# A change to a kernel

A Trainium2 kernel in Tile. Each change is traced through the code before it is run; then its result is given, and at the end why.

## The inputs

From the reference program:

~~~python
D_MODEL = 1024
BATCH = 1
SEQ = 1024
DEPTH = 1
CTX_LEN = 256
GRID_W = 64
CHUNK = 128
ROWS_PER_CHUNK = CHUNK // GRID_W
MIX_W = D_MODEL
S5_W = D_MODEL // 4
GM_W = MIX_W - S5_W
GM_HEAD_DIM = 128
GM_HEADS = GM_W // GM_HEAD_DIM
S5_GROUP = 16
S5_GROUPS = S5_W // S5_GROUP
S5_STATE = 64
IN_COLS = S5_W + 2 * GM_W
N_EXPERTS = 16
CAPACITY_FACTOR = 2
D_FF = 2816
ALPHA = (2.0 * DEPTH) ** 0.25
BETA = (8.0 * DEPTH) ** -0.25
LN_EPS = 1e-6
kernel_name = 'hybrid_gmlp_s5_ecmoe_prefix_dit_block'
_first_inputs = setup_inputs
_narrow_inputs = setup_inputs
~~~

The reference program's inputs, by name, type and shape:

~~~text
x: float32 [1, 1024, 1024]
c: float32 [1, 1024]
ctx: float32 [1, 256, 1024]
c_ctx: float32 [1024]
w_ada: float32 [1, 1024, 6144]
b_ada: float32 [1, 6144]
w_in: float32 [1, 1024, 1792]
gm_ws: float32 [1, 6, 128, 128]
gm_bs: float32 [1, 6, 128]
s5_a_re: float32 [1, 2, 16, 64]
s5_a_im: float32 [1, 2, 16, 64]
s5_log_step: float32 [1, 2, 16]
s5_b_re: float32 [1, 2, 16, 64, 16]
s5_b_im: float32 [1, 2, 16, 64, 16]
s5_c_re: float32 [1, 2, 16, 16, 64]
s5_c_im: float32 [1, 2, 16, 16, 64]
s5_d: float32 [1, 16, 16]
s5_w_glu: float32 [1, 256, 256]
s5_b_glu: float32 [1, 256]
w_out: float32 [1, 1024, 1024]
ln1_g: float32 [1, 1024]
ln1_b: float32 [1, 1024]
w_router: float32 [1, 1024, 16]
moe_w_gate: float32 [1, 16, 1024, 2816]
moe_w_up: float32 [1, 16, 1024, 2816]
moe_w_down: float32 [1, 16, 2816, 1024]
ln2_g: float32 [1, 1024]
ln2_b: float32 [1, 1024]
~~~

## The kernel

This version passes the check below.

~~~python
import math
from contextlib import ExitStack
import concourse.bass as bass
import concourse.tile as tile
from concourse import mybir
from concourse._compat import with_exitstack
F32 = mybir.dt.float32
F32R = mybir.dt.float32r
BF = mybir.dt.bfloat16
I32 = mybir.dt.int32
AF = mybir.ActivationFunctionType
OP = mybir.AluOpType
PSUM = bass.MemoryType.PSUM
D = 1024
SEQ = 1024
NT = SEQ // 128
E = 16
DFF = 2816
ALPHA = 2.0 ** 0.25
LN_EPS = 1e-6
MAGIC = 12582912.0
PI = math.pi
PPE = 33
RAW_A = 2
RAW_B = 6
HB = 4
AHEAD = 2
SMALL = [("ident", 128), ("combo", 130), ("before", 128), ("cc", 16), ("b_ada", 48), ("gm_bs", 6), ("b_glu", 2),
         ("w_router", 128), ("dcol", 16), ("tidx", 8), ("pidx", 1), ("slots", 128)]
def bc(ap, shape):
    return ap.to_broadcast(shape)
class S5:
    def __init__(self, nc, pool, psum, psum_tr, ident, par, dcol):
        self.nc, self.p, self.ps, self.ptr = nc, pool, psum, psum_tr
        self.ident, self.par, self.dcol = ident, par, dcol
    def t(self, name, *shape, tag=None, bufs=None):
        kw = {}
        if bufs:
            kw["bufs"] = bufs
        return self.p.tile([128, *shape], F32, name=name, tag=tag or name, **kw)
    def exp(self, out, x, w):
        nc, v = self.nc, self.nc.vector
        xc, n, r, p = w[:, 0], w[:, 1], w[:, 2], w[:, 3]
        v.tensor_scalar(xc, x, -88.0, 88.3, op0=OP.max, op1=OP.min)
        v.tensor_scalar(n, xc, 1.4426950408889634, MAGIC, op0=OP.mult, op1=OP.add)
        v.tensor_scalar(n, n, -MAGIC, None, op0=OP.add)
        v.scalar_tensor_tensor(r, n, -0.693359375, xc, op0=OP.mult, op1=OP.add)
        v.scalar_tensor_tensor(r, n, 2.12194440e-4, r, op0=OP.mult, op1=OP.add)
        v.tensor_scalar(p, r, 1.0 / 5040, None, op0=OP.mult)
        for k in (720, 120, 24, 6, 2, 1):
            v.scalar_tensor_tensor(p, p, 1.0 / k, r, op0=OP.add, op1=OP.mult)
        e = w[:, 4].bitcast(I32)
        v.tensor_scalar(e, n, 127.0, 8388608.0, op0=OP.add, op1=OP.mult)
        v.scalar_tensor_tensor(out, p, 1.0, w[:, 4], op0=OP.add, op1=OP.mult)
    def cmul(self, o, a, b, t):
        v = self.nc.vector
        v.tensor_tensor(t[0], a[0], b[0], OP.mult)
        v.tensor_tensor(t[1], a[1], b[1], OP.mult)
        v.tensor_tensor(t[2], a[0], b[1], OP.mult)
        v.tensor_tensor(t[3], a[1], b[0], OP.mult)
        v.tensor_tensor(o[0], t[0], t[1], OP.subtract)
        v.tensor_tensor(o[1], t[2], t[3], OP.add)
    def powers(self, out, base, n, t, sq):
        v = self.nc.vector
        v.memset(out[0][:, :, 0:1], 1.0)
        v.memset(out[1][:, :, 0:1], 0.0)
        v.tensor_copy(out[0][:, :, 1:2], base[0])
        v.tensor_copy(out[1][:, :, 1:2], base[1])
        k, i, cur = 2, 0, base
        while k < n:
            nxt = (sq[0][:, :, i:i + 1], sq[1][:, :, i:i + 1])
            self.cmul(nxt, cur, cur, [x[:, :, 0:1] for x in t])
            m = min(k, n - k)
            self.cmul([o[:, :, k:k + m] for o in out], [o[:, :, 0:m] for o in out],
                      [bc(x, [128, 16, m]) for x in nxt], [x[:, :, 0:m] for x in t])
            cur, k, i = nxt, k + m, i + 1
        return cur
    def flip(self, out, src, n, order):
        for c in range(2):
            o = out[c].rearrange("p (q d r) k -> p q d r k", q=4, d=2)
            s = src[c].rearrange("p (q d r) k -> p q d r k", q=4, d=2)
            for d in range(2):
                x = s[:, :, d, :, 0:n]
                self.nc.vector.tensor_copy(o[:, :, d], x if order[d] > 0 else x[:, :, :, ::-1])
    def params(self, small):
        nc, v = self.nc, self.nc.vector
        par = small.tile([128, 560], F32, name="s5par")
        nc.sync.dma_start(par, self.par[:, 0:560])
        pc = self.t("pc", 512)
        nc.sync.dma_start(pc, self.par[:, 560:1072])
        ar, ai, ls = par[:, 0:16], par[:, 16:32], par[:, 32:48]
        br = par[:, 48:304].rearrange("p (c h) -> p c h", h=16)
        bi = par[:, 304:560].rearrange("p (c h) -> p c h", h=16)
        self.cr = pc[:, 0:256].rearrange("p (c h) -> p c h", h=16)
        self.ci = pc[:, 256:512].rearrange("p (c h) -> p c h", h=16)
        w = small.tile([128, 24, 16], F32, name="s5w")
        step, rho, th, m = w[:, 5], w[:, 6], w[:, 7], w[:, 8]
        self.exp(step, ls, w)
        v.tensor_tensor(rho, ar, step, OP.mult)
        v.tensor_tensor(th, ai, step, OP.mult)
        self.exp(m, rho, w)
        n, r, a = w[:, 9], w[:, 10], w[:, 11]
        v.tensor_scalar(n, th, 1.0 / (2 * PI), MAGIC, op0=OP.mult, op1=OP.add)
        v.tensor_scalar(n, n, -MAGIC, None, op0=OP.add)
        c1 = 6.28125
        c2 = round((2 * PI - c1) * 2 ** 20) / 2.0 ** 20
        c3 = 2 * PI - c1 - c2
        v.scalar_tensor_tensor(r, n, -c1, th, op0=OP.mult, op1=OP.add)
        v.scalar_tensor_tensor(r, n, -c2, r, op0=OP.mult, op1=OP.add)
        v.scalar_tensor_tensor(r, n, -c3, r, op0=OP.mult, op1=OP.add)
        v.tensor_scalar(r, r, -3.1415925, 3.1415925, op0=OP.max, op1=OP.min)
        v.scalar_tensor_tensor(a, r, -1.0, r, op0=OP.mult, op1=OP.max)
        v.tensor_scalar(a, a, -1.0, PI / 2, op0=OP.mult, op1=OP.add)
        cs = (w[:, 12], w[:, 13])
        nc.scalar.activation(cs[1], r, AF.Sin)
        nc.scalar.activation(cs[0], a, AF.Sin)
        lam = (w[:, 14], w[:, 15])
        v.tensor_tensor(lam[0], m, cs[0], OP.mult)
        v.tensor_tensor(lam[1], m, cs[1], OP.mult)
        inv, x, y, lm = w[:, 16], w[:, 17], w[:, 18], w[:, 19]
        v.tensor_tensor(x, ar, ar, OP.mult)
        v.tensor_tensor(y, ai, ai, OP.mult)
        v.tensor_tensor(x, x, y, OP.add)
        v.reciprocal(inv, x)
        v.tensor_scalar(lm, lam[0], -1.0, None, op0=OP.add)
        fr, fi = w[:, 20], w[:, 21]
        v.tensor_tensor(x, lm, ar, OP.mult)
        v.tensor_tensor(y, lam[1], ai, OP.mult)
        v.tensor_tensor(x, x, y, OP.add)
        v.tensor_tensor(fr, x, inv, OP.mult)
        v.tensor_tensor(x, lam[1], ar, OP.mult)
        v.tensor_tensor(y, lm, ai, OP.mult)
        v.tensor_tensor(x, x, y, OP.subtract)
        v.tensor_tensor(fi, x, inv, OP.mult)
        self.bb = (self.t("bbr", 16, 16), self.t("bbi", 16, 16))
        self.bbn = self.t("bbn", 16, 16)
        t4 = [small.tile([128, 16, 16], F32, name=f"s5t{i}") for i in range(4)]
        self.cmul(self.bb, (bc(fr[:, :, None], [128, 16, 16]), bc(fi[:, :, None], [128, 16, 16])), (br, bi), t4)
        v.tensor_scalar(self.bbn, self.bb[1], -1.0, None, op0=OP.mult)
        self.r8 = self.t("r8", 16)
        v.tensor_tensor(x, m, m, OP.mult)
        v.tensor_tensor(x, x, x, OP.mult)
        v.tensor_tensor(self.r8, x, x, OP.mult)
        pw = [small.tile([128, 16, 16], F32, name=f"s5p{i}") for i in range(2)]
        sq = [small.tile([128, 16, 4], F32, name=f"s5q{i}") for i in range(2)]
        self.powers(pw, [x[:, :, None] for x in lam], 9, t4, sq)
        self.pa = [self.t(f"pa{i}", 16, 9) for i in range(2)]
        self.pb = [self.t(f"pb{i}", 16, 8) for i in range(2)]
        self.flip(self.pa, pw, 9, (1, -1))
        self.flip(self.pb, pw, 8, (-1, 1))
        t1 = [x[:, :, 0:1] for x in t4]
        ph = [w[:, 22][:, :, None], w[:, 23][:, :, None]]
        c0 = [x[:, :, None] for x in cs]
        self.cmul(ph, c0, c0, t1)
        self.cmul(c0, ph, ph, t1)
        self.cmul(ph, c0, c0, t1)
        v.tensor_tensor(x, w[:, 22], w[:, 22], OP.mult)
        v.tensor_tensor(y, w[:, 23], w[:, 23], OP.mult)
        v.tensor_tensor(x, x, y, OP.add)
        v.tensor_scalar(x, x, -0.5, 1.5, op0=OP.mult, op1=OP.add)
        for c in range(2):
            v.tensor_tensor(w[:, 22 + c], w[:, 22 + c], x, OP.mult)
        w8 = self.powers(pw, ph, 16, t4, sq)
        self.eb = [self.t(f"eb{i}", 16, 16) for i in range(2)]
        self.flip(self.eb, pw, 16, (1, -1))
        w16 = [x[:, :, 3:4] for x in sq]
        self.cmul(w16, w8, w8, t1)
        b16 = [w[:, 12 + c][:, :, None] for c in range(2)]
        for c in range(2):
            v.tensor_copy(b16[c], w16[c])
        self.powers(pw, b16, 10, t4, sq)
        self.ea = [self.t(f"ea{i}", 16, 10) for i in range(2)]
        self.flip(self.ea, pw, 10, (1, -1))
    def tmps(self, *shape):
        n = 1
        for s in shape:
            n *= s
        r = []
        for i in range(2):
            x = self.t(f"tmp{i}", 640, tag=f"tmp{i}")[:, 0:n]
            if len(shape) == 3:
                x = x.rearrange("p (a b c) -> p a b c", a=shape[0], b=shape[1])
            elif len(shape) == 2:
                x = x.rearrange("p (a b) -> p a b", a=shape[0])
            r.append(x)
        return r
    def cmul2(self, o, a, b, t, conj=False):
        v = self.nc.vector
        v.tensor_tensor(t[0], a[0], b[0], OP.mult)
        v.tensor_tensor(t[1], a[1], b[1], OP.mult)
        yield
        v.tensor_tensor(o[0], t[0], t[1], OP.add if conj else OP.subtract)
        v.tensor_tensor(t[0], a[0], b[1], OP.mult)
        yield
        v.tensor_tensor(t[1], a[1], b[0], OP.mult)
        v.tensor_tensor(o[1], t[0], t[1], OP.subtract if conj else OP.add)
        yield
    def lift_b(self, q):
        c = slice(4 * q, 4 * q + 4)
        sh = [128, 4, 8, 16]
        bl = [self.t(f"bl{i}", 4, 8, 16, tag=f"bp{i}") for i in range(2)]
        yield from self.cmul2(bl, [bc(x[:, c, :, None], sh) for x in self.pb], [bc(x[:, c, None, :], sh) for x in self.bb],
                   self.tmps(4, 8, 16))
        yield
        self.blT = [self.t(f"blT{i}", 4, 128) for i in range(2)]
        for i in range(2):
            ps = self.ptr()
            for k in range(4):
                self.nc.tensor.transpose(ps[:, k * 128:(k + 1) * 128], bl[i][:, k].rearrange("p j h -> p (j h)"),
                                         self.ident)
            self.nc.scalar.activation(self.blT[i].rearrange("p c x -> p (c x)"), ps, AF.Copy)
    def lift_c(self, q):
        c = slice(4 * q, 4 * q + 4)
        sh = [128, 4, 9, 16]
        self.cx = [self.t(f"cx{i}", 4, 9, 16) for i in range(2)]
        yield from self.cmul2(self.cx, [bc(x[:, c, :, None], sh) for x in self.pa],
                   [bc(x[:, c, None, :], sh) for x in (self.cr, self.ci)], self.tmps(4, 9, 16))
    def phasors(self, q):
        c = slice(4 * q, 4 * q + 4)
        sh = [128, 4, 10, 16]
        e = [self.t(f"e{i}", 4, 160) for i in range(2)]
        yield from self.cmul2([x.rearrange("p c (a b) -> p c a b", a=10) for x in e],
                   [bc(x[:, c, :, None], sh) for x in self.ea], [bc(x[:, c, None, :], sh) for x in self.eb],
                   self.tmps(4, 10, 16))
        self.e = e
    def toeplitz(self, q, dma):
        nc, v = self.nc, self.nc.vector
        yield
        t0 = self.t("t0", 2, 2, 15, 16)
        for gp in range(2):
            ps = self.ptr()
            rows = slice(gp * 64, gp * 64 + 64)
            for d in range(2):
                for r in range(2):
                    cc = d * 2 + r
                    for i, bb in enumerate((self.bb[0], self.bbn)):
                        nc.tensor.matmul(ps[0:16, cc * 128:(cc + 1) * 128], bb[rows, 4 * q + cc, :],
                                         self.cx[i][rows, cc, d:d + 8, :].rearrange("p b h -> p (b h)"),
                                         start=(i == 0), stop=(i == 1))
            x = ps.rearrange("p (d r b h) -> p d r b h", d=2, r=2, b=8)[0:16]
            o = t0[0:16, :, gp]
            nc.scalar.activation(o[:, :, 7:15, :], x[:, 0], AF.Copy)
            nc.scalar.activation(o[:, :, 0:7, :], x[:, 1, :, 0:7], AF.Copy)
            v.tensor_tensor(o[:, :, 7, :], o[:, :, 7, :], x[:, 1, :, 7], OP.add)
        yield
        t0 = t0.rearrange("p r g b h -> p (r g) b h")
        for g in range(4):
            v.scalar_tensor_tensor(t0[0:16, g, 7, :], self.ident[0:16, 0:16],
                                   self.dcol[0:16, 4 * q + g:4 * q + g + 1], t0[0:16, g, 7, :],
                                   op0=OP.mult, op1=OP.add)
        self.T = self.t("T", 4, 128)
        for j in range(8):
            dma(self.T[j * 16:(j + 1) * 16],
                t0[0:16].rearrange("p g b h -> p g (b h)")[:, :, (7 - j) * 16:(7 - j) * 16 + 128])
    def drive(self, q, u, mm):
        nc, v = self.nc, self.nc.vector
        self.z = [self.t(f"z{i}", 4, 160) for i in range(2)]
        for d in range(2):
            ps = []
            for i in range(2):
                p = mm()
                ps.append(p[:, 0:320].rearrange("p (r n) -> p r n", r=2))
                for r in range(2):
                    for gp in range(2):
                        rows = slice(gp * 64, gp * 64 + 64)
                        g = 4 * q + 2 * r + gp
                        w = self.blT[i][:, d * 2 + r, rows]
                        if d == 0:
                            nc.tensor.matmul(p[rows, r * 160:r * 160 + 160], w, u[:, g, :], start=True, stop=True)
                        else:
                            nc.tensor.matmul(p[rows, r * 160:r * 160 + 128], w, u[:, g, 32:160], start=True,
                                             stop=True)
                            nc.tensor.matmul(p[rows, r * 160 + 128:r * 160 + 160], w, u[:, g, 0:32], start=True,
                                             stop=True)
            c = slice(2 * d, 2 * d + 2)
            yield
            yield from self.cmul2([x[:, c] for x in self.z], [x[:, c] for x in self.e], ps, self.tmps(2, 160), conj=True)
    def scan(self, q):
        v = self.nc.vector
        for i in range(2):
            for c in range(4):
                z = self.z[i][:, c]
                if c >= 2:
                    z = z[:, ::-1]
                if c % 2 == 0:
                    yield
                v.tensor_tensor_scan(z, bc(self.r8[:, 4 * q + c:4 * q + c + 1], [128, 160]), z, 0.0, OP.mult, OP.add)
        self.P = [self.t(f"P{i}", 4, 128, tag=f"bp{i}") for i in range(2)]
        for d in range(2):
            c = slice(2 * d, 2 * d + 2)
            n = slice(31, 159) if d == 0 else slice(1, 129)
            er, ei = (x[:, c, n] for x in self.e)
            zr, zi = (x[:, c, n] for x in self.z)
            t = self.tmps(2, 128)
            yield
            v.tensor_tensor(t[0], er, zr, OP.mult)
            v.tensor_tensor(t[1], ei, zi, OP.mult)
            v.tensor_tensor(self.P[0][:, c], t[0], t[1], OP.subtract)
            yield
            v.tensor_tensor(t[0], er, zi, OP.mult)
            v.tensor_tensor(t[1], ei, zr, OP.mult)
            v.scalar_tensor_tensor(self.P[1][:, c], t[0], -1.0, t[1], op0=OP.mult, op1=OP.subtract)
    def read(self, q, u, mm):
        nc = self.nc
        out = []
        for gp in range(2):
            ps = mm()
            rows = slice(gp * 64, gp * 64 + 64)
            for r in range(2):
                g = 2 * r + gp
                o = ps[:, r * 128:(r + 1) * 128]
                nc.tensor.matmul(o, u[:, 4 * q + g, 32:160], self.T[:, g, :], start=True, stop=False)
                for d in range(2):
                    cc = d * 2 + r
                    for i in range(2):
                        nc.tensor.matmul(o, self.P[i][rows, cc, :],
                                         self.cx[i][rows, cc, 1 - d:9 - d, :].rearrange("p b h -> p (b h)"),
                                         start=False, stop=(d == 1 and i == 1))
            out.append(ps[:, 0:256].rearrange("p (r i h) -> p r i h", r=2, i=8))
        return out
@with_exitstack
def block_kernel(ctx: ExitStack, tc: tile.TileContext, a: dict, out: bass.AP):
    nc = tc.nc
    v, act, pe, pool = nc.vector, nc.scalar, nc.tensor, nc.gpsimd
    dram = ctx.enter_context(tc.tile_pool(name="dram", bufs=1, space=bass.MemoryType.DRAM))
    K = ctx.enter_context(tc.tile_pool(name="consts", bufs=1))
    RAW = ctx.enter_context(tc.tile_pool(name="raw", bufs=1))
    ps = ctx.enter_context(tc.tile_pool(name="psum", bufs=1, space=PSUM))
    ctx.enter_context(tc.manual_schedule())
    def mm():
        return ps.tile([128, 512], F32, name="mm", bufs=4)
    def trp():
        return ps.tile([128, 512], F32, name="tr", bufs=2)
    def acp():
        return ps.tile([128, 512], F32, name="ac", bufs=2)
    x_d = a["x"].rearrange("(t p) d -> t p d", p=128)
    mix_d = dram.tile([NT, 128, 768], F32, name="mix_d")
    n2_d = dram.tile([SEQ, D], F32, name="n2_d")
    acc_d = dram.tile([SEQ, D], F32, name="acc_d")
    src = [a["w_ada"][i] for i in range(8)] + [a["w_in"][i] for i in range(7)]
    src += [a["w_ada"][i] for i in range(8, 16)]
    src += [a["w_out"][i] for i in range(4)]
    src += [a["w_ada"][i] for i in range(16, 24)]
    n_pre = len(src)
    src += [a["w_moe"][i] for i in range(E * PPE)]
    raw = {}
    state = {"next": 0, "extra": None}
    def load_next():
        i = state["next"]
        if i >= len(src):
            return
        j = i - n_pre
        if i < 8:
            t = T_.tile([128, 2048], F32, name="rawa", bufs=8)
        elif state["extra"] is not None and j >= RAW_A and j % (RAW_A + RAW_B) >= RAW_A:
            t = state["extra"].tile([128, 2048], F32, name="rawx", bufs=RAW_B)
        else:
            t = RAW.tile([128, 2048], F32, name="raw", bufs=RAW_A)
        nc.sync.dma_start(t, src[i])
        raw[i] = t
        state["next"] = i + 1
    sp = K.tile([128, a["small"].shape[1]], F32, name="sp")
    nc.sync.dma_start(sp, a["small"])
    off = {}
    o = 0
    for name, w in SMALL:
        off[name] = sp[:, o:o + w]
        o += w
    ident, combo, before = off["ident"], off["combo"], off["before"]
    bcol = off["b_ada"].rearrange("p (c o) -> p c o", o=1)
    w_r = off["w_router"].rearrange("p (k e) -> p k e", e=E)
    mhalf = K.tile([128, 8], F32, name="mhalf")
    v.memset(mhalf, -0.5)
    def stats(x, st, mv, rstd):
        n = x.shape[1] // 512
        for i in range(n):
            v.bn_stats(st[:, i], x[:, i * 512:(i + 1) * 512])
        v.bn_aggr(mv, st)
        pool.tensor_scalar(rstd, mv[:, 1:2], LN_EPS, None, op0=OP.add)
        pool.tensor_tensor(rstd, rstd, mhalf[:, 0:1], OP.pow)
    def open_pool(name, side=None):
        c = tc.tile_pool(name=name, bufs=1, side=side) if side else tc.tile_pool(name=name, bufs=1)
        return c, c.__enter__()
    def close(c):
        c.__exit__(None, None, None)
    def row_stats(x):
        st = K.tile([128, 2, 6], F32, name="st", bufs=3)
        mv = K.tile([128, 2], F32, name="mv", bufs=3)
        rstd = K.tile([128, 1], F32, name="rstd", bufs=3)
        stats(x, st, mv, rstd)
        return mv, rstd
    pa, A_ = open_pool("s5", "right")
    pt, T_ = open_pool("ada")
    for _ in range(8):
        load_next()
    s_t = K.tile([128, 8, 32], F32, name="s_t")
    v.memset(s_t, 0.0)
    act.activation(s_t[:, :, 0:2], off["cc"].rearrange("p (k c) -> p k c", c=2), AF.Silu)
    s5 = S5(nc, A_, acp, trp, ident, a["s5par"], off["dcol"])
    psm, sm = open_pool("s5small", "right")
    s5.params(sm)
    close(psm)
    mod1 = K.tile([128, 16, 2], F32, name="mod1")
    mod2 = K.tile([128, 16], F32, name="mod2")
    def ada_piece(i, p):
        t = raw[i].rearrange("p (k n) -> p k n", k=8)
        for r in range(2):
            for c in range(4):
                k = 2 * c + r
                pe.matmul(p[32 * c:32 * c + 32], s_t[:, k, :], t[:, k, :], start=(r == 0), stop=(r == 1),
                          tile_position=(0, 32 * c))
    def ada_pair(i, pl):
        p = mm()
        ada_piece(i, p[:, 0:256])
        ada_piece(i + 1, p[:, 256:512])
        rows = pl.tile([128, 512], F32, name="arow", bufs=2)
        act.activation(rows, p, AF.Copy)
        return rows
    cols1 = acp()
    for i in range(0, 8, 2):
        rows = ada_pair(i, T_)
        for c in range(4):
            k = 2 * i + c
            pe.matmul(cols1[:, 2 * k:2 * k + 2], rows[:, c * 128:(c + 1) * 128], combo[:, 0:2], start=True, stop=True)
    c1 = cols1[:, 0:32].rearrange("p (c o) -> p c o", o=2)
    v.tensor_tensor(mod1, c1, bc(bcol[:, 0:16], [128, 16, 2]), OP.add)
    v.tensor_scalar(mod1[:, 8:16], mod1[:, 8:16], 1.0, None, op0=OP.add)
    close(pt)
    pw, W_ = open_pool("workA")
    p0, A0 = open_pool("phaseA")
    for _ in range(RAW_A):
        load_next()
    xmH = A0.tile([128, 8, SEQ], F32R, name="xmH")
    xmL = A0.tile([128, 8, SEQ], F32R, name="xmL")
    zk = A_.tile([128, 8, 256], F32, name="zk")
    U = A_.tile([128, 16, 160], F32, name="U")
    def conv_w(i):
        h = A0.tile([128, 8, 256], F32R, name="wh", bufs=2)
        l = A0.tile([128, 8, 256], F32R, name="wl", bufs=2)
        t = raw[i].rearrange("p (k n) -> p k n", k=8)
        act.activation(h, t, AF.Copy)
        v.tensor_tensor(l, t, h.bitcast(F32), OP.subtract)
        load_next()
        return h, l
    def prep(src_ap, mod, hi, lo):
        xt = W_.tile([128, D], F32, name="xt", bufs=2)
        nc.sync.dma_start(xt, src_ap)
        mv, rstd = row_stats(xt)
        v.tensor_scalar(xt, xt, mv[:, 0:1], rstd, op0=OP.subtract, op1=OP.mult)
        for half in range(2):
            p = trp()
            for c in range(4):
                k = 4 * half + c
                pe.transpose(p[:, c * 128:(c + 1) * 128], xt[:, k * 128:(k + 1) * 128], ident)
            t = W_.tile([128, 4, 128], F32, name="xmt", bufs=2)
            for c in range(4):
                k = 4 * half + c
                act.activation(t[:, c], p[:, c * 128:(c + 1) * 128], AF.Identity, scale=mod[:, 8 + k:9 + k],
                               bias=mod[:, k:k + 1])
            s = slice(4 * half, 4 * half + 4)
            act.activation(hi[:, s], t, AF.Copy)
            v.tensor_tensor(lo[:, s], t, hi[:, s].bitcast(F32), OP.subtract)
    def proj(p, xh, xl, w):
        for k in range(8):
            pe.matmul(p, xh[:, k], w[0][:, k], start=(k == 0), stop=False)
            pe.matmul(p, xh[:, k], w[1][:, k], start=False, stop=False)
            pe.matmul(p, xl[:, k], w[0][:, k], start=False, stop=(k == 7))
    wc = conv_w(8)
    zc = zk
    pend = []
    def z_s5(xh, xl, dst):
        p = mm()
        proj(p[:, 0:256], xh, xl, wc)
        z = W_.tile([128, 256], F32, name="zs5", bufs=2)
        act.activation(z, p[:, 0:256], AF.Copy)
        act.dma_start(dst, z)
    for t in range(2):
        s = slice((6 + t) * 128, (7 + t) * 128)
        ch, cl = xmH[:, :, s], xmL[:, :, s]
        prep(a["ctx"][t * 128:(t + 1) * 128], mod1[:, :, 1], ch, cl)
        z_s5(ch, cl, zc[t * 16:(t + 1) * 16])
    def by_group(q, n):
        t = W_.tile([128, 4, 8, 16], F32, name="zt", bufs=1)
        act.activation(t[0:n], zk.rearrange("p j (g h) -> p g j h", h=16)[0:n, 4 * q:4 * q + 4], AF.Copy)
        return t.rearrange("p g j h -> p g (j h)")
    p = trp()
    for q in range(4):
        t = by_group(q, 32)
        for g in range(4):
            c = 4 * q + g
            pe.transpose(p[:, c * 32:(c + 1) * 32], t[0:32, g], ident[0:32, 0:32])
    act.activation(U[:, :, 0:32], p.rearrange("p (g c) -> p g c", g=16), AF.Copy)
    for t in range(NT):
        s = slice(t * 128, (t + 1) * 128)
        prep(x_d[t], mod1[:, :, 0], xmH[:, :, s], xmL[:, :, s])
        z_s5(xmH[:, :, s], xmL[:, :, s], zk[t * 16:(t + 1) * 16])
    yk = []
    def s5_flow():
        for q in range(4):
            zt = by_group(q, 128)
            p = trp()
            for g in range(4):
                pe.transpose(p[:, g * 128:(g + 1) * 128], zt[:, g], ident)
            act.activation(U[:, 4 * q:4 * q + 4, 32:160], p.rearrange("p (g c) -> p g c", g=4), AF.Copy)
            yield
        yk.append(A_.tile([128, 8, 256], F32, name="yk", tag="zk"))
        for q in range(4):
            yield from s5.lift_b(q)
            yield from s5.lift_c(q)
            yield from s5.phasors(q)
            yield from s5.toeplitz(q, nc.sync.dma_start)
            yield from s5.drive(q, U, acp)
            yield from s5.scan(q)
            yield
            r = s5.read(q, U, acp)
            for gp in range(2):
                o = yk[0].rearrange("p i (g h) -> p g i h", g=16)[:, 4 * q + gp:4 * q + 4:2]
                act.activation(o, r[gp], AF.Gelu_apprx_tanh)
            yield
    flow = s5_flow()
    def pull(n):
        for _ in range(n):
            next(flow, None)
    ws = W_.tile([128, 6, 128], F32, name="ws")
    nc.sync.dma_start(ws, a["gm_ws"])
    live = {}
    def head_a(h, t):
        s = slice(t * 128, (t + 1) * 128)
        p = mm()
        proj(p[:, 0:256], xmH[:, :, s], xmL[:, :, s], wc)
        uv = W_.tile([128, 256], F32, name="uv", bufs=4)
        act.activation(uv, p[:, 0:256], AF.Gelu_apprx_tanh)
        st = W_.tile([128, 1, 6], F32, name="hst", bufs=4)
        mv = W_.tile([128, 2], F32, name="hmv", bufs=4)
        rstd = W_.tile([128, 1], F32, name="hrstd", bufs=4)
        v.bn_stats(st[:, 0], uv[:, 128:256])
        v.bn_aggr(mv, st)
        pool.tensor_scalar(rstd, mv[:, 1:2], LN_EPS, None, op0=OP.add)
        pool.tensor_tensor(rstd, rstd, mhalf[:, 0:1], OP.pow)
        v.tensor_scalar(uv[:, 128:256], uv[:, 128:256], mv[:, 0:1], rstd, op0=OP.subtract, op1=OP.mult)
        live[h, t] = uv
    def head_b(h, t):
        uv = live.pop((h, t))
        p = mm()
        pe.matmul(p[:, 0:128], ws[:, h, :], uv[:, 128:256], start=True, stop=True)
        m = W_.tile([128, 128], F32, name="mixu", bufs=4)
        v.scalar_tensor_tensor(m, p[:, 0:128], off["gm_bs"][:, h:h + 1], uv[:, 0:128], op0=OP.add, op1=OP.mult)
        nc.sync.dma_start(mix_d[t, :, h * 128:(h + 1) * 128], m)
    def ada_row(i, half, row, pl):
        rows = ada_pair(i, pl)
        load_next()
        load_next()
        p = trp()
        pe.matmul(p, combo[:, 2:130], rows, start=True, stop=True)
        s = slice(512 * half, 512 * half + 512)
        v.tensor_tensor(row[:, s], p, row[:, s], OP.add)
    def ada_cols(i, j, pl):
        rows = ada_pair(i, pl)
        load_next()
        load_next()
        p = trp()
        for c in range(4):
            pe.matmul(p[:, 2 * c:2 * c + 2], rows[:, c * 128:(c + 1) * 128], combo[:, 0:2], start=True, stop=True)
        v.tensor_tensor(mod2[:, j:j + 4, None], p[:, 0:8].rearrange("p (c o) -> p c o", o=2)[:, :, 0:1],
                        bcol[:, 24 + j:28 + j], OP.add)
        if j >= 8:
            v.tensor_scalar(mod2[:, j:j + 4], mod2[:, j:j + 4], 1.0, None, op0=OP.add)
    units = [(h, t) for h in range(6) for t in range(NT)]
    wn = conv_w(9)
    for i, (h, t) in enumerate(units):
        if t == 0:
            wc = wn
        if t == 3 and h + 1 < 6:
            wn = conv_w(10 + h)
        head_a(h, t)
        pull(3)
        if i >= 2:
            head_b(*units[i - 2])
    for u in units[-2:]:
        head_b(*u)
    close(p0)
    close(pw)
    pb1, B1 = open_pool("phaseB1")
    g1row = B1.tile([128, D], F32, name="g1row")
    nc.sync.dma_start(g1row, bc(a["b_ada"][0:1, 2048:3072], [128, D]))
    ada_row(15, 0, g1row, B1)
    ada_row(17, 1, g1row, B1)
    ada_cols(19, 0, B1)
    ada_cols(21, 4, B1)
    for _ in flow:
        pass
    wglu = B1.tile([128, 2, 256], F32, name="wglu")
    nc.sync.dma_start(wglu, a["w_glu"])
    gT = A_.tile([128, 2, SEQ], F32, name="gT", tag="U")
    for ch in range(2):
        for b in range(2):
            p = trp()
            for c in range(4):
                pe.transpose(p[:, c * 128:(c + 1) * 128], yk[0][:, 4 * b + c, ch * 128:(ch + 1) * 128], ident)
            o = gT[:, ch].rearrange("p (k i) -> p i k", i=8)[:, 4 * b:4 * b + 4]
            act.activation(o, p.rearrange("p (i k) -> p i k", i=4), AF.Copy)
    sH = B1.tile([128, 2, SEQ], F32R, name="sH", bufs=1)
    sL = B1.tile([128, 2, SEQ], F32R, name="sL", bufs=1)
    for b in range(2):
        for ch in range(2):
            p = mm()
            s = slice(512 * b, 512 * b + 512)
            for k in range(2):
                pe.matmul(p, wglu[:, k, ch * 128:(ch + 1) * 128], gT[:, k, s], start=(k == 0), stop=(k == 1))
            sg = B1.tile([128, 512], F32, name="sg", bufs=2)
            act.activation(sg, p, AF.Sigmoid, bias=off["b_glu"][:, ch:ch + 1], scale=1.0)
            v.tensor_tensor(sg, sg, gT[:, ch, s], OP.mult)
            act.activation(sH[:, ch, s], sg, AF.Copy)
            v.tensor_tensor(sL[:, ch, s], sg, sH[:, ch, s].bitcast(F32), OP.subtract)
    close(pa)
    pb2, B_ = open_pool("phaseB2")
    woH = B1.tile([128, 8, D], F32R, name="woH")
    woL = B1.tile([128, 8, D], F32R, name="woL")
    for i in range(4):
        t = raw[23 + i].rearrange("p (k n) -> p k n", k=2)
        s = slice(2 * i, 2 * i + 2)
        act.activation(woH[:, s], t, AF.Copy)
        v.tensor_tensor(woL[:, s], t, woH[:, s].bitcast(F32), OP.subtract)
        load_next()
    ada_cols(27, 8, B1)
    ada_cols(29, 12, B1)
    l1g = B_.tile([128, D], F32, name="l1g")
    l1b = B_.tile([128, D], F32, name="l1b")
    nc.sync.dma_start(l1g, bc(a["lnrows"][0:1], [128, D]))
    nc.sync.dma_start(l1b, bc(a["lnrows"][1:2], [128, D]))
    lg = K.tile([128, NT, E], F32, name="lg")
    loaded = {}
    def b_load(t):
        ml = B_.tile([128, 768], F32, name="ml", bufs=2)
        nc.sync.dma_start(ml, mix_d[t])
        xt = B_.tile([128, D], F32, name="xr", bufs=2)
        nc.sync.dma_start(xt, x_d[t])
        loaded[t] = ml, xt
    mixT = {}
    def b_tr(t):
        ml = loaded[t][0]
        mh = B_.tile([128, 6, 128], F32R, name="mh", bufs=2)
        mL = B_.tile([128, 6, 128], F32R, name="mL", bufs=2)
        for c0, n in ((0, 4), (4, 2)):
            p = trp()
            for c in range(n):
                pe.transpose(p[:, c * 128:(c + 1) * 128], ml[:, (c0 + c) * 128:(c0 + c + 1) * 128], ident)
            x = p[:, 0:n * 128].rearrange("p (c k) -> p c k", c=n)
            act.activation(mh[:, c0:c0 + n], x, AF.Copy)
            v.tensor_tensor(mL[:, c0:c0 + n], x, mh[:, c0:c0 + n].bitcast(F32), OP.subtract)
        mixT[t] = mh, mL
    def b_mm(t):
        xt = loaded[t][1]
        mh, mL = mixT[t]
        s = slice(t * 128, (t + 1) * 128)
        r = B_.tile([128, D], F32, name="r", bufs=2)
        for half in range(2):
            n = slice(512 * half, 512 * half + 512)
            p = mm()
            for k in range(8):
                xh, xl = (sH[:, k, s], sL[:, k, s]) if k < 2 else (mh[:, k - 2], mL[:, k - 2])
                pe.matmul(p, xh, woH[:, k, n], start=(k == 0), stop=False)
                pe.matmul(p, xh, woL[:, k, n], start=False, stop=False)
                pe.matmul(p, xl, woH[:, k, n], start=False, stop=(k == 7))
            v.tensor_tensor(r[:, n], p, g1row[:, n], OP.mult)
        v.scalar_tensor_tensor(r, xt, ALPHA, r, op0=OP.mult, op1=OP.add)
        mv, rstd = row_stats(r)
        v.scalar_tensor_tensor(r, r, mv[:, 0:1], l1g, op0=OP.subtract, op1=OP.mult)
        v.scalar_tensor_tensor(r, r, rstd, l1b, op0=OP.mult, op1=OP.add)
        st = B_.tile([128, D], F32, name="accst", bufs=1)
        act.activation(st, r, AF.Copy, scale=ALPHA)
        nc.sync.dma_start(acc_d[s], st)
        mv, rstd = row_stats(r)
        n2 = B_.tile([128, D], F32, name="n2", bufs=2)
        v.tensor_scalar(n2, r, mv[:, 0:1], rstd, op0=OP.subtract, op1=OP.mult)
        nc.sync.dma_start(n2_d[s], n2)
        mixT[t] = n2
    def b_route(t):
        n2 = mixT[t]
        hT = B_.tile([128, 8, 128], F32, name="hT", bufs=1)
        for half in range(2):
            p = trp()
            for c in range(4):
                k = 4 * half + c
                pe.transpose(p[:, c * 128:(c + 1) * 128], n2[:, k * 128:(k + 1) * 128], ident)
            for c in range(4):
                k = 4 * half + c
                act.activation(hT[:, k], p[:, c * 128:(c + 1) * 128], AF.Identity, scale=mod2[:, 8 + k:9 + k],
                               bias=mod2[:, k:k + 1])
        p = acp()
        for k in range(8):
            pe.matmul(p[:, 0:E], hT[:, k], w_r[:, k], start=(k == 0), stop=(k == 7))
        v.tensor_copy(lg[:, t], p[:, 0:E])
    b_load(0)
    b_load(1)
    b_tr(0)
    for t in range(NT):
        if t + 1 < NT:
            b_tr(t + 1)
        b_mm(t)
        if t + 2 < NT:
            b_load(t + 2)
        if t >= 1:
            b_route(t - 1)
    b_route(NT - 1)
    close(pb2)
    close(pb1)
    C_ = ctx.enter_context(tc.tile_pool(name="phaseC", bufs=1))
    g2row = C_.tile([128, D], F32, name="g2row")
    nc.sync.dma_start(g2row, bc(a["b_ada"][0:1, 5120:6144], [128, D]))
    ada_row(31, 0, g2row, C_)
    ada_row(33, 1, g2row, C_)
    state["extra"] = C_
    for _ in range(RAW_B):
        load_next()
    mx = C_.tile([128, NT, 1], F32, name="mx")
    aff = C_.tile([128, NT, E], F32, name="aff")
    v.tensor_reduce(mx[:, :, 0], lg, axis=mybir.AxisListType.X, op=OP.max)
    v.tensor_tensor(aff, lg, bc(mx, [128, NT, E]), OP.subtract)
    act.activation(aff, aff, AF.Exp)
    v.tensor_reduce(mx[:, :, 0], aff, axis=mybir.AxisListType.X, op=OP.add)
    v.reciprocal(mx, mx)
    v.tensor_tensor(aff, aff, bc(mx, [128, NT, E]), OP.mult)
    aux = C_.tile([128, NT, E, 5], BF, name="aux")
    res = C_.tile([128, NT, E], F32, name="res")
    tidx = off["tidx"].rearrange("p (t o) -> p t o", o=1)
    v.tensor_copy(aux[:, :, :, 0], bc(tidx, [128, NT, E]))
    v.tensor_copy(aux[:, :, :, 1], bc(off["pidx"][:, None, :], [128, NT, E]))
    v.tensor_copy(aux[:, :, :, 2], aff)
    v.tensor_tensor(res, aff, aux[:, :, :, 2], OP.subtract)
    v.tensor_copy(aux[:, :, :, 3], res)
    v.tensor_tensor(res, res, aux[:, :, :, 3], OP.subtract)
    v.tensor_copy(aux[:, :, :, 4], res)
    slots = off["slots"]
    ones1 = C_.tile([128, 1], BF, name="ones1")
    v.memset(ones1, 1.0)
    route = {}
    def route_flow(e):
        row = C_.tile([128, NT, 128], F32, name="affrow", bufs=1)
        for half in range(2):
            p = trp()
            for c in range(4):
                pe.transpose(p[:, c * 128:(c + 1) * 128],
                             aff[:, 4 * half + c, e:e + 1].to_broadcast([128, 128]), ident)
            act.activation(row[:, 4 * half:4 * half + 4], p.rearrange("p (c k) -> p c k", c=4), AF.Copy)
            yield
        rk = C_.tile([128, NT], F32, name="rk", bufs=1)
        for c in range(NT):
            gt = C_.tile([128, NT + 1, 128], BF, name="gt", bufs=2)
            s = aff[:, c, e:e + 1]
            v.tensor_scalar(gt[:, :c + 1], row[:, :c + 1], s, None, op0=OP.is_lt)
            if c + 1 < NT:
                v.tensor_scalar(gt[:, c + 1:NT], row[:, c + 1:], s, None, op0=OP.is_le)
            v.scalar_tensor_tensor(gt[:, NT], row[:, c], s, before, op0=OP.is_equal, op1=OP.mult)
            yield
            p = trp()
            for cc in range(NT):
                pe.matmul(p[:, cc:cc + 1], gt[:, cc], ones1, start=True, stop=(cc != c))
                if cc == c:
                    pe.matmul(p[:, c:c + 1], gt[:, NT], ones1, start=False, stop=True)
            if c == 0:
                v.tensor_copy(rk, p[:, 0:NT])
            else:
                v.tensor_tensor(rk, rk, p[:, 0:NT], OP.add)
        oh = C_.tile([128, NT, 128], BF, name="oh", bufs=1)
        for c in range(NT):
            v.tensor_scalar(oh[:, c], slots, rk[:, c:c + 1], None, op0=OP.is_equal)
        yield
        p = trp()
        for c in range(NT):
            pe.matmul(p[:, 0:5], oh[:, c], aux[:, c, e, :], start=(c == 0), stop=(c == NT - 1))
        ax = C_.tile([128, 8], F32, name="ax", bufs=2)
        v.tensor_copy(ax[:, 0:5], p[:, 0:5])
        idx = C_.tile([128, 1], I32, name="idx", bufs=2)
        v.scalar_tensor_tensor(idx, ax[:, 0:1], 128.0, ax[:, 1:2], op0=OP.mult, op1=OP.add)
        v.tensor_tensor(ax[:, 5:6], ax[:, 2:3], ax[:, 3:4], OP.add)
        v.tensor_tensor(ax[:, 6:7], ax[:, 5:6], ax[:, 4:5], OP.add)
        xg = C_.tile([128, D], F32, name="xg", bufs=1)
        pool.indirect_dma_start(out=xg, out_offset=None, in_=n2_d,
                                in_offset=bass.IndirectOffsetOnAxis(ap=idx[:, :1], axis=0))
        yield
        yield
        yield
        XH = C_.tile([128, 8, 128], F32R, name="XH", bufs=2)
        XL = C_.tile([128, 8, 128], F32R, name="XL", bufs=2)
        for half in range(2):
            p = trp()
            for c in range(4):
                k = 4 * half + c
                pe.transpose(p[:, c * 128:(c + 1) * 128], xg[:, k * 128:(k + 1) * 128], ident)
            t = C_.tile([128, 4, 128], F32, name="xgt", bufs=1)
            for c in range(4):
                k = 4 * half + c
                act.activation(t[:, c], p[:, c * 128:(c + 1) * 128], AF.Identity, scale=mod2[:, 8 + k:9 + k],
                               bias=mod2[:, k:k + 1])
            s = slice(4 * half, 4 * half + 4)
            act.activation(XH[:, s], t, AF.Copy)
            v.tensor_tensor(XL[:, s], t, XH[:, s].bitcast(F32), OP.subtract)
            yield
        route[e] = XH, XL, ax, idx
    seq = []
    for e in range(E):
        for n in range(6):
            g = n < 5
            b = n_pre + e * PPE + (n * 6)
            seq += [(e, n, "g", j, b + j) for j in range(2 if g else 1)]
            seq += [(e, n, "u", j, b + (2 if g else 1) + j) for j in range(2 if g else 1)]
            m = n - 1
            if n:
                seq += [(e, m, "d", j, n_pre + e * PPE + m * 6 + 4 + j) for j in range(2)]
        seq += [(e, 5, "d", 0, n_pre + e * PPE + 32)]
    conv = {}
    cpos = [0]
    def conv_next():
        if cpos[0] >= len(seq):
            return
        i = seq[cpos[0]][4]
        cpos[0] += 1
        h = C_.tile([128, 2048], F32R, name="eh", bufs=HB)
        l = C_.tile([128, 2048], F32R, name="el", bufs=HB)
        act.activation(h, raw[i], AF.Copy)
        v.tensor_tensor(l, raw[i], h.bitcast(F32), OP.subtract)
        conv[i] = h, l
        load_next()
    r0 = route_flow(0)
    for _ in r0:
        pass
    for _ in range(AHEAD):
        conv_next()
    nxt = None
    cur = {}
    n_scat = 0
    for (e, n, kind, j, i) in seq:
        XH, XL, ax, idx = route[e]
        if n == 0 and kind == "g" and j == 0:
            nxt = route_flow(e + 1) if e + 1 < E else iter(())
            cur["y"] = [acp(), acp()]
        conv_next()
        h, l = conv.pop(i)
        if kind in "gu":
            if j == 0:
                cur[kind] = mm()
            w = 512 if n < 5 else 256
            kk = 2048 // w
            hh = h.rearrange("p (k n) -> p k n", k=kk)
            ll = l.rearrange("p (k n) -> p k n", k=kk)
            p = cur[kind][:, 0:w]
            for c in range(kk):
                k = kk * j + c
                pe.matmul(p, XH[:, k], hh[:, c], start=(k == 0), stop=False)
                pe.matmul(p, XH[:, k], ll[:, c], start=False, stop=False)
                pe.matmul(p, XL[:, k], hh[:, c], start=False, stop=(k == 7))
            if k == 7 and kind == "g":
                hs = C_.tile([128, 512], F32, name="hs", bufs=2)
                act.activation(hs[:, 0:w], p, AF.Silu)
                cur["hs"] = hs
            elif k == 7:
                hs = cur["hs"]
                v.tensor_tensor(hs[:, 0:w], p, hs[:, 0:w], OP.mult)
                cur["hid", n] = hs
                if n == 5:
                    pass
        else:
            if j == 0:
                hs = cur.pop(("hid", n))
                nk = 4 if n < 5 else 2
                p = trp()
                for c in range(nk):
                    pe.transpose(p[:, c * 128:(c + 1) * 128], hs[:, c * 128:(c + 1) * 128], ident)
                tH = C_.tile([128, 512], F32R, name="tH", bufs=2)
                tL = C_.tile([128, 512], F32R, name="tL", bufs=2)
                act.activation(tH[:, 0:nk * 128], p[:, 0:nk * 128], AF.Copy)
                v.tensor_tensor(tL[:, 0:nk * 128], p[:, 0:nk * 128], tH[:, 0:nk * 128].bitcast(F32), OP.subtract)
                cur["t"] = tH, tL
            tH, tL = cur["t"]
            hh = h.rearrange("p (k n) -> p k n", k=2)
            ll = l.rearrange("p (k n) -> p k n", k=2)
            for c in range(2):
                k = 2 * j + c
                first = n == 0 and k == 0
                last = n == 5 and k == 1
                sl = slice(k * 128, (k + 1) * 128)
                for half in range(2):
                    y = cur["y"][half]
                    m = slice(512 * half, 512 * half + 512)
                    pe.matmul(y, tH[:, sl], hh[:, c, m], start=first, stop=False)
                    pe.matmul(y, tH[:, sl], ll[:, c, m], start=False, stop=False)
                    pe.matmul(y, tL[:, sl], hh[:, c, m], start=False, stop=last)
            if n == 5:
                yt = C_.tile([128, D], F32, name="yt", bufs=2)
                for half in range(2):
                    m = slice(512 * half, 512 * half + 512)
                    v.scalar_tensor_tensor(yt[:, m], cur["y"][half], ax[:, 6:7], g2row[:, m], op0=OP.mult,
                                           op1=OP.mult)
                pool.indirect_dma_start(out=acc_d, out_offset=bass.IndirectOffsetOnAxis(ap=idx[:, :1], axis=0),
                                        in_=yt, in_offset=None, compute_op=OP.add)
        next(nxt, None)
        if n == 5 and kind == "d":
            for _ in nxt:
                pass
    l2g = C_.tile([128, D], F32, name="l2g", tag="affrow")
    l2b = C_.tile([128, D], F32, name="l2b", tag="xg")
    nc.sync.dma_start(l2g, bc(a["lnrows"][2:3], [128, D]))
    nc.sync.dma_start(l2b, bc(a["lnrows"][3:4], [128, D]))
    out_t = out.rearrange("o (t p) d -> (o t) p d", p=128)
    acc_t = acc_d.rearrange("(t p) d -> t p d", p=128)
    for t in range(NT):
        r = C_.tile([128, D], F32, name="fin", tag="rawx", bufs=RAW_B)
        nc.sync.dma_start(r, acc_t[t])
        st = C_.tile([128, 2, 6], F32, name="fst", bufs=3)
        mv = C_.tile([128, 2], F32, name="fmv", bufs=3)
        rstd = C_.tile([128, 1], F32, name="frstd", bufs=3)
        stats(r, st, mv, rstd)
        v.scalar_tensor_tensor(r, r, mv[:, 0:1], l2g, op0=OP.subtract, op1=OP.mult)
        v.scalar_tensor_tensor(r, r, rstd, l2b, op0=OP.mult, op1=OP.add)
        nc.sync.dma_start(out_t[t], r)
def kernel(**inputs):
    import numpy as _np
    import concourse.bacc as _bacc
    import concourse.tile as _tile
    from concourse import mybir as _mybir
    from concourse.bass_utils import run_bass_kernel_spmd as _run
    g = {k: _np.asarray(x) for k, x in inputs.items()}
    f32 = _np.float32
    con = _np.ascontiguousarray
    def kp(w):
        return w.reshape(-1, 128, w.shape[1]).transpose(1, 0, 2)
    def split(w, n):
        p, k, m = w.shape
        return w.reshape(p, k, m // n, n).transpose(2, 0, 1, 3).reshape(m // n, p, k * n)
    arr = {}
    arr["x"] = g["x"][0]
    arr["ctx"] = g["ctx"][0]
    arr["w_ada"] = split(kp(g["w_ada"][0]), 256)
    arr["b_ada"] = g["b_ada"]
    w_in = kp(g["w_in"][0])
    u, vv = w_in[:, :, 256:1024], w_in[:, :, 1024:1792]
    chunks = [w_in[:, :, 0:256]]
    for h in range(6):
        s = slice(128 * h, 128 * h + 128)
        chunks.append(_np.concatenate([u[:, :, s], vv[:, :, s]], axis=2))
    arr["w_in"] = _np.stack([c.reshape(128, 2048) for c in chunks])
    arr["gm_ws"] = g["gm_ws"][0].transpose(2, 0, 1)
    arr["w_glu"] = kp(g["s5_w_glu"][0])
    arr["w_out"] = kp(g["w_out"][0]).reshape(128, 4, 2, D).transpose(1, 0, 2, 3).reshape(4, 128, 2048)
    arr["lnrows"] = _np.concatenate([g["ln1_g"], g["ln1_b"], g["ln2_g"], g["ln2_b"]], axis=0)
    def cols(m):
        m = m.reshape(2, 4, 2, 2, 64, *m.shape[3:])
        m = _np.moveaxis(m, (3, 4, 1, 0, 2), (0, 1, 2, 3, 4))
        return m.reshape(128, -1)
    ls = _np.broadcast_to(g["s5_log_step"][0][:, :, None], (2, 16, 64))
    arr["s5par"] = _np.concatenate(
        [cols(g["s5_a_re"][0]), cols(g["s5_a_im"][0]), cols(ls), cols(g["s5_b_re"][0]), cols(g["s5_b_im"][0]),
         cols(g["s5_c_re"][0].transpose(0, 1, 3, 2)), cols(g["s5_c_im"][0].transpose(0, 1, 3, 2))], axis=1)
    combo = _np.zeros((128, 130), f32)
    for r in range(4):
        combo[32 * r, 0] = 1.0
        combo[32 * r + 1, 1] = 1.0
        combo[32 * r, 2:] = 1.0
    dcol = _np.zeros((128, 16), f32)
    dcol[0:16] = g["s5_d"][0].T
    part = {
        "ident": _np.eye(128, dtype=f32),
        "combo": combo,
        "before": _np.triu(_np.ones((128, 128), f32), 1),
        "cc": _np.stack([g["c"][0].reshape(8, 128).T, g["c_ctx"].reshape(8, 128).T], axis=2).reshape(128, 16),
        "b_ada": g["b_ada"][0].reshape(48, 128).T,
        "gm_bs": g["gm_bs"][0].T,
        "b_glu": g["s5_b_glu"][0].reshape(2, 128).T,
        "w_router": kp(g["w_router"][0]).reshape(128, 128),
        "dcol": dcol,
        "tidx": _np.broadcast_to(_np.arange(8, dtype=f32), (128, 8)),
        "pidx": _np.arange(128, dtype=f32)[:, None],
        "slots": _np.broadcast_to(_np.arange(128, dtype=f32), (128, 128)),
    }
    arr["small"] = _np.concatenate([part[n] for n, w in SMALL], axis=1)
    moe = _np.empty((E, PPE, 128, 2048), f32)
    wg, wu, wd = g["moe_w_gate"][0], g["moe_w_up"][0], g["moe_w_down"][0]
    for e in range(E):
        kg, ku, kd = kp(wg[e]), kp(wu[e]), kp(wd[e])
        for n in range(6):
            s = slice(512 * n, min(512 * n + 512, DFF))
            b = 6 * n
            if n < 5:
                for j in range(2):
                    moe[e, b + j] = kg[:, 4 * j:4 * j + 4, s].reshape(128, 2048)
                    moe[e, b + 2 + j] = ku[:, 4 * j:4 * j + 4, s].reshape(128, 2048)
                    moe[e, b + 4 + j] = kd[:, 4 * n + 2 * j:4 * n + 2 * j + 2].reshape(128, 2048)
            else:
                moe[e, b] = kg[:, :, s].reshape(128, 2048)
                moe[e, b + 1] = ku[:, :, s].reshape(128, 2048)
                moe[e, b + 2] = kd[:, 20:22].reshape(128, 2048)
    arr["w_moe"] = moe.reshape(E * PPE, 128, 2048)
    nc = _bacc.Bacc("TRN2", target_bir_lowering=False, num_devices=1)
    arrays, args = {}, {}
    for name, x in arr.items():
        x = con(x)
        arrays[f"in_{name}"] = x
        args[name] = nc.dram_tensor(f"in_{name}", x.shape, _mybir.dt.from_np(x.dtype), kind="ExternalInput").ap()
    o = nc.dram_tensor("out_0", (1, SEQ, D), _mybir.dt.float32, kind="ExternalOutput").ap()
    with _tile.TileContext(nc) as tc:
        block_kernel(tc, args, o)
    r = _run(nc, [arrays], core_ids=[0])
    return r.results[0]["out_0"]
~~~

## The check

Each version is built for the chip and then run in the instruction-level simulator with its race detector on. The run must end, and the outputs must be finite and agree with the reference within bounds. A version can fail by a data race, a semaphore race, a deadlock, NaN or inf, wrong values, a read of memory that it has not written, or a refusal by the build. The simulator fills memory that was never written with NaN and refuses most reads of bytes that still belong to an earlier tile. Tile gives a tile its slot at its first write; tiles of one tag take their slots in the order in which the code first writes them, while other ready work may be reordered; a deadlock over slots is found when the kernel is built. The race detector takes semaphore waits and drains, with what follows from them, as order. Queue order serves between TensorE's matmuls and transposes, except in the row-tile case below; on another engine it does not order a compute instruction's write after an earlier compute instruction's read, whatever the distance. It also counts as data races, when nothing orders them, two engines on one PSUM bank and 32-partition quadrant, reads included; two matmuls from different row tiles of one tiling mode into one bank and quadrant; and two Pool instructions in which different Q7 cores both read or both write the same 16 partitions, the cores being counted from each operand's start partition. A wait on an engine's compute instruction covers its earlier compute instructions. Most reads of SBUF or PSUM bytes last written under another tensor's name are refused, padding included.

## Change 1, to the kernel above

~~~diff
--- before.py
+++ after.py
@@ -22,9 +22,9 @@
 PI = math.pi
 PPE = 33
 RAW_A = 2
-RAW_B = 6
-HB = 4
-AHEAD = 2
+RAW_B = 3
+HB = 6
+AHEAD = 4
 SMALL = [("ident", 128), ("combo", 130), ("before", 128), ("cc", 16), ("b_ada", 48), ("gm_bs", 6), ("b_glu", 2),
          ("w_router", 128), ("dcol", 16), ("tidx", 8), ("pidx", 1), ("slots", 128)]
 def bc(ap, shape):
@@ -788,7 +788,7 @@
             for c in range(4):
                 k = 4 * half + c
                 pe.transpose(p[:, c * 128:(c + 1) * 128], xg[:, k * 128:(k + 1) * 128], ident)
-            t = C_.tile([128, 4, 128], F32, name="xgt", bufs=1)
+            t = C_.tile([128, 4, 128], F32, name="xgt", tag="arow", bufs=2)
             for c in range(4):
                 k = 4 * half + c
                 act.activation(t[:, c], p[:, c * 128:(c + 1) * 128], AF.Identity, scale=mod2[:, 8 + k:9 + k],
@@ -887,7 +887,7 @@
                     pe.matmul(y, tH[:, sl], ll[:, c, m], start=False, stop=False)
                     pe.matmul(y, tL[:, sl], hh[:, c, m], start=False, stop=last)
             if n == 5:
-                yt = C_.tile([128, D], F32, name="yt", bufs=2)
+                yt = C_.tile([128, D], F32, name="yt", bufs=1)
                 for half in range(2):
                     m = slice(512 * half, 512 * half + 512)
                     v.scalar_tensor_tensor(yt[:, m], cur["y"][half], ax[:, 6:7], g2row[:, m], op0=OP.mult,
~~~

### Trace

1. The diff in order.
 - `RAW_B` 6→3: tag `rawx` goes from six to three slots, the period in `load_next` from 8 to 5, the warm-up loop from six loads to three, and `fin` to three slots.
 - `HB` 4→6: tags `eh` and `el`, 8192 bytes a slot.
 - `AHEAD` 2→4: four `conv_next` calls before the main loop.
 - `xgt`: tag `arow`, bufs 2.
 - `yt`: one slot.

2. Space. K holds about 5120 bytes and RAW 16384. In C_: g2row 4096, arow 4096, rawx 24576, mx/aff/aux/res/ones1 2368, affrow 4096, rk 32, gt 4608, oh 2048, ax and idx 128, xg 4096, XH and XL 16384, eh and el 98304, hs 4096, tH and tL 8192, yt 4096, final statistics 384. That is 181600, and 203104 with K and RAW. The Trainium skill's SBUF page gives about 208 KiB usable. It fits by about 9,700.

3. `xgt` on `arow`. An `arow` slot is `[128, 512]` F32, 2048 bytes; `[128, 4, 128]` F32 is also 2048. The ada rows in C_ are last read by the matmuls of `ada_row(33, ...)`, before `route_flow(0)`. Each half of `t` is fully written by four activations before `XH` and `XL` read it. Nothing holds a slot across a cycle here.

4. `yt` with one slot. Expert e+1 writes it first at its last chunk, and must wait for the scatter of expert e. For its data, that scatter waits on `yt`, `idx` and the DRAM accumulator, none of which needs expert e+1.

5. `eh`/`el`. Before trip p, four conversions are made, and the trip adds one before popping its own: five live, against six slots. Conversion p+4 needs no slot of a later trip. Closed by count.

6. Which loads go where? Loads so far: 8, then `RAW_A` 2 gives 10; seven `conv_w` give 17; four ada pairs give 25; four `w_out` pieces give 29; two `ada_cols` give 33; two `ada_row` give 37. `n_pre` is 8+7+8+4+8 = 35, so j=0,1 lie in `raw`. The warm-up brings j=2,3,4 into `rawx`. From then on `j % 5 >= 2` chooses `rawx`, and residues 0 and 1 choose `raw`, which has two slots.

7. Order of conversion from `seq`, e=0: n=0 gives 0,1,2,3; n=1 gives 6,7,8,9,4,5; n=2 gives 12,13,14,15,10,11. The down pieces are loaded before the next block's gate and up pieces but converted after them. Does each tag have enough slots while they are held?

8. First trips. In `raw` come 0,1,5,6. At conversion 6, pieces 0 and 1 are released, and 5 and 6 take the two slots. In `rawx` come 2,3,4,7,8,9. Load 9 meets 4,7,8 held, but conversion 7 comes next and frees a slot; a free slot, not a fixed rotation, suffices. This block passes on that reading. After 4 and 5 are converted, `raw` is free for 10 and 11.

9. Middle trip, n=2. Pieces 10 and 11 have residues 0 and 1: both `raw` slots. Pieces 12,13,14 have residues 2,3,4 and use `rawx`. Piece 15 has residue 0: `raw` again. It is converted at position 13, by when 5+13 = 18 loads, 0..17, have been traced, so `raw[15]` exists as an object. Its first write still needs a slot. Both are held by 10 and 11, whose last readers are `act.activation(h, raw[i], AF.Copy)` and the subtraction at positions 14 and 15.

10. Can conversion 10 go ahead of 15? Both write new `eh` tiles, and tiles of one tag are first written in code order, so 15's `eh` comes first. It reads piece 15, whose load waits for 10 or 11 to be released, which waits for their conversions. The cycle closes, whichever free slot is preferred. Six `eh` slots do not help, since the order is fixed rather than the count.

11. Does the old split agree? Period 8: pieces 10 and 11 have residues 2 and 3, in `rawx` with six slots. When a down pair has residues 0 and 1, the next four pieces have residues 2 to 5, all `rawx`. With period 5 the fourth wraps back to residue 0. Last trip: `d` pieces at 33e+32 are converted after their gate and up with no following block between, a milder case.

12. Ranking. Space, `xgt`, `yt` and the `eh` count raise no fault. The slot cycle at expert 0, piece 15, is certain on every schedule and is met at build, before any value is computed. The forecast is a deadlock over the two `raw` slots.

Verdict before the run: it deadlocks (chance of passing: 3 in 100).

### Result

The version deadlocked.

~~~text
DeadlockException: Deadlock detected!
Tile raw_5584 (needed by I-5585, InstDMACopy from kernel.py::359) is waiting for a slot of tag 'raw' (without tag= or offset=, a tile's tag is its name) of pool 'raw' (bufs=2); all of that tag's slots are held by raw_5431, raw_5457.
If the tiles on a line above must be live at the same time, raise bufs= for their tag or give some of them another tag.
  line 1001, in kernel: with _tile.TileContext(nc) as tc:
~~~

## Trying a fix

Steps 9 and 10 found it: tag `raw`, bufs=2, likely held by pieces 10 and 11 (raw_5431, raw_5457), with piece 15 as raw_5584. `RAW_B = 3` set it off. Down pieces need a tag apart from gate and up pieces, without another slot.

~~~diff
--- before.py
+++ after.py
@@ -353,5 +353,5 @@
         if i < 8:
             t = T_.tile([128, 2048], F32, name="rawa", bufs=8)
-        elif state["extra"] is not None and j >= RAW_A and j % (RAW_A + RAW_B) >= RAW_A:
+        elif state["extra"] is not None and j % PPE % 6 < 4:
             t = state["extra"].tile([128, 2048], F32, name="rawx", bufs=RAW_B)
         else:
~~~

Down pieces at offsets 4 and 5 now use `raw`; all others use `rawx`, the lone last down piece included. Counting only loads up to the piece being converted, at most two down pieces hold `raw` and one piece holds `rawx`. A blocked down load waits only for downs converted before the next needed block. Slots and the 203104-byte total stay the same. The remaining risk is a fault the deadlock hid. Chance of passing: 90 in 100.

The patched version passed the check.

The run confirms that the pieces now convert without a slot deadlock and that space, race and value checks pass; the patched version was not run on a chip. It cures the fault and keeps every setting of the change, but gives up the even rotation over five slots. The forecast's "all others use `rawx`" is false for pieces 0 and 1, loaded into `raw` earlier; thus load 4 first waits for piece 0, no down piece.

## Why change 1 failed

Two orders disagree: `load_next` fetches in storage order, while `seq` converts the next block's gate and up pieces before the waiting down pair. The rule that decides is the check's: tiles of one tag are first written in code order, so the `eh` tile of a down piece cannot overtake that of an earlier conversion. Before the change, period 8 kept a gate or up piece out of `raw` while a down pair held both slots.

On a chip. The build stops while the instructions are being ordered, so no program exists and nothing reaches a chip.

The trace in hindsight. Steps 9 and 10 decided it, and both hold. Step 6's 37 loads against `n_pre` 35, step 9's loads 0..17 and positions 13, 14 and 15, and step 2's 203104 bytes recount correctly. The result settles that a build deadlock over `raw` comes first; that expert 0 is the place is likely rather than stated by the message. The patched version's pass leaves no objection to the space, the `arow` sharing, the single `yt` slot or the six `eh` slots, all of which it keeps.

To carry over. When a change alters the number of slots for streamed loads or the way the loads are divided between tags, list the load order beside the order of last use and replay each tag's slots, looking for a place where a later-loaded piece must be used before any of the earlier-loaded pieces that hold all the slots of its tag.
